# A change to a kernel

A Trainium2 kernel in raw Bass. Each change is traced through the code before it is run; then its result is given, and at the end why.

## The inputs

From the reference program:

~~~python
D_MODEL = 1024
BATCH = 1
SEQ = 256
DEPTH = 2
D_FF = 2816
FFN_RESID = 0.5
EPS = 1e-6
GM_WIDTH = 512
GM_GROUPS = 4
GM_GROUP_DIM = GM_WIDTH // GM_GROUPS
GM_CHUNK = 128
MLA_HEADS = 8
MLA_Q_RANK = 384
MLA_KV_RANK = 256
MLA_NOPE = 64
MLA_ROPE = 32
MLA_QK_DIM = MLA_NOPE + MLA_ROPE
MLA_V = 64
MLA_WIDTH = MLA_HEADS * MLA_V
ROPE_THETA = 10000.0
Q_BLOCK = 128
SSD_HEADS = 8
SSD_HEAD_DIM = 64
SSD_INNER = SSD_HEADS * SSD_HEAD_DIM
SSD_GROUPS = 2
SSD_STATE = 128
SSD_CONV = 4
SSD_CHUNK = 128
SSD_CONV_DIM = SSD_INNER + 2 * SSD_GROUPS * SSD_STATE
N_BRANCH = 3
BRANCH_WIDTH = 512
IN_WIDTHS = (2 * GM_WIDTH, MLA_Q_RANK, MLA_KV_RANK, MLA_ROPE, SSD_INNER, SSD_CONV_DIM, SSD_HEADS, N_BRANCH * D_MODEL)
IN_COLS = sum(IN_WIDTHS)
IN_OFFSETS = tuple(int(v) for v in np.cumsum(IN_WIDTHS)[:-1])
GRID_W = 64
CTX_LEN = 256
N_MIXERS = 4
MIX_RET, MIX_NAT, MIX_POOL, MIX_SWA = 0, 1, 2, 3
N_RET = len(range(MIX_RET, DEPTH, N_MIXERS))
NEG_INF = -1e30
ROPE_BASE = 10000.0
def setup_inputs(seed=0):
    out = dict(first_inputs(seed))
    for name, value in second_inputs(seed + 1).items():
        if name != "x":
            out[name + "_2"] = value
    return out
def setup_inputs(seed=0):
    import zlib
    import numpy as np
    out = dict(_drawn_inputs(seed))
    spreads = {}
    factors = {'gm_v_norm': 7.884,
     'mla_q_norm': 8.0,
     'mla_kv_norm': 6.185,
     'mla_q_gain': 8.0,
     'mla_k_gain': 8.0,
     'ssd_conv_b': 3.112,
     'b_mod_2': 6.347,
     'norm_g_2': 8.0,
     'ret_gn_g_2': 8.0,
     'nat_rpb_2': 64.0,
     'final_norm_g_2': 8.63}
    for name, (base, spread) in spreads.items():
        noise = np.random.default_rng([zlib.crc32(name.encode()), seed]).standard_normal(out[name].shape)
        drawn = base * np.exp(spread * noise) if base else spread * noise
        out[name] = jnp.asarray(drawn.astype(out[name].dtype))
    for name, factor in factors.items():
        out[name] = (out[name] * factor).astype(out[name].dtype)
    return out
~~~

## The kernel

This version passes the check below. Parts that the changes do not touch are left out, as marked.

~~~python
from contextlib import ExitStack
import concourse.bass as bass
from concourse import mybir
F32 = mybir.dt.float32
F32R = mybir.dt.float32r
I32 = mybir.dt.int32
ALU = mybir.AluOpType
ACT = mybir.ActivationFunctionType
AX = mybir.AxisListType.X
P = 128
D = 1024
KD = D // P
# ... lines 13 to 15 left out
KF = DFF // P
# ... lines 17 to 29 left out
NRAW = 3
NSPLIT = 4
# ... lines 32 to 45 left out
    if name in (("f1", 0), ("last",)) or t != last_tile(name):
# ... lines 47 to 62 left out
C_IDENT, C_U, C_CAUSAL, C_ONES, C_NAT, C_FREQ, C_FLIP, C_END = (
# ... lines 64 to 88 left out
        self.bank_of, self.freed, self.params = {}, {}, 16
        self.held, self.units = {}, dict.fromkeys(RINGS, 0)
# ... lines 91 to 108 left out
    def inc(self, stage, *key, also=(), frees=None):
        name = f"{self.name}_{KIND.get((self.name, stage), stage)}"
        n = self.l.count[name] = self.l.count.get(name, 0) + 1
        for event in ((stage, *key), *also):
            self.l.events[event] = (name, n)
        if frees is not None:
            self.l.freed[frees] = (name, n)
        return self.l.sem(name), 1
    def at(self, *event):
        return self.l.value(event)
# ... lines 119 to 121 left out
    def add(self, key, src, kt, n, by_columns=False):
# ... lines 123 to 132 left out
class Modulation:
    def __init__(self, slabs, w):
        self.halves, self.loads, self.steps, self.sums, self.rows, self.turns, self.columns = [], {}, {}, {}, {}, {}, {}
        for name, parts in MOD_PARTS.items():
            first, base = slabs.index[name, "gate", 0], len(self.halves)
            point = [mod_point(name, len(parts), i) for i in range(KD * len(parts))]
            for i, at in enumerate(point):
                c, k = parts[i // KD], i % KD
                q = base + i // 2
                if k % 2 == 0:
                    l, part = divmod(c, PARTS)
                    src = w["w_mod_2"][l][P * k:P * k + 2 * P, D * part:D * part + D]
# ... lines 145 to 207 left out
        for i, part in enumerate("qk"):
            s.add(("r" + part, h), rows(m, 0, KD, 1024 * i + 256 * h, 256), KD, 256, by_columns=True)
        for i, part in enumerate("vg"):
# ... lines 211 to 217 left out
    for i, part in enumerate("qk"):
# ... lines 219 to 227 left out
def build(nc, w, consts, out, known):
    slabs = plan(w)
    mods = Modulation(slabs, w)
    with ExitStack() as ctx:
# ... lines 232 to 247 left out
        cols = place("cols", [P, 4, P])
# ... lines 249 to 261 left out
        xT = {512: (place("xTh", [P, KD, 512], F32R), place("xTl", [P, KD, 512], F32R))}
        xT256 = place("xT256", [P, KD, 2, 256], F32R, off=R0)
        xT[256] = xT256[:, :, 0, :], xT256[:, :, 1, :]
# ... lines 265 to 272 left out
        rowt = arena("rowt", [P, 4, P], 24 * KB)
# ... lines 274 to 347 left out
        ident = cst[:, C_IDENT:C_IDENT + P]
        upper = cst[:, C_U:C_U + P]
        ones = cst[:, C_ONES:C_ONES + P]
        banks = ctx.enter_context(nc.psum_tensor("bank", [P, BANKS, 512], F32))
        bank = [banks[:, i, :] for i in range(BANKS)]
# ... lines 353 to 355 left out
        def unit(*key):
            return bank[L.known.bank_of[key]] if L.known else bank[0]
# ... lines 358 to 368 left out
        def row_loads():
# ... lines 370 to 384 left out
            yield rowt[CC + 8:CC + 16, 2, :], w["c_ctx_2"].rearrange("(k p) -> k p", p=P)
        ROWS = (114, 104, 88, 72)
# ... lines 387 to 393 left out
        def view(tile, key):
            _, _, kt, n, _ = slabs.items[slabs.index[key]]
            return tile[:, 0:kt * n].rearrange("p (k n) -> p k n", n=n)
        def part_views(key, part):
            i = slabs.part_index[key, part]
            _, _, k0, kt, c0, n = slabs.parts[i]
            src = view(raw[slabs.index[key] % NRAW], key)[:, k0:k0 + kt, c0:c0 + n]
            hi, lo = (t[i % NSPLIT][:, 0:kt * n].rearrange("p (k n) -> p k n", n=n) for t in (whi, wlo))
            return src, hi, lo
        def pieces_of(src):
            return src if isinstance(src, tuple) else (src,)
# ... lines 405 to 412 left out
        def _(sp):
            e = Signals(L, "sp")
            def slab_range(a, b):
                for s in range(a, b):
                    key, src, _, _, _ = slabs.items[s]
                    if s >= NRAW:
                        old, _, _, _, parts = slabs.items[s - NRAW]
                        sp.wait_ge(*e.at("hi", old, parts - 1))
                        sp.wait_ge(*e.at("lo", old, parts - 1))
                    c0 = 0
                    for piece in pieces_of(src):
# ... lines 424 to 426 left out
                    for q in mods.loads.get(s, ()):
# ... lines 428 to 430 left out
                        if name not in (("f1", 0), ("f1", 1), ("g1", 0)) and n < 2:
                            sp.wait_ge(*e.at("turn", name, KD - 1))
                        sp.dma_start(mraw[q % 2][:, :, :], part).then_inc(mod_landed[q % 2], 16)
            for t in range(2):
                sp.dma_start(X[:, t, :], w["x"][0, t * P:(t + 1) * P, :]).then_inc(L.sem(f"x{t}_landed"), 16)
                for n in range(2):
                    L.events["X", ("f1", 0), t, n] = (f"x{t}_landed", 16)
            sp.dma_start(cst[:, 0:P], consts["cst"][:, 0:P]).then_inc(L.sem("ident_landed"), 16)
            dst, src = next(row_loads())
            sp.dma_start(dst, src).then_inc(L.sem("gains_landed"), 16)
# ... lines 441 to 453 left out
        def _(pe):
            e = Signals(L, "pe")
            def new(*key, ring="all"):
                u = RINGS[ring][L.units[ring] % len(RINGS[ring])]
                L.units[ring] += 1
                L.bank_of[key] = u
                if u in L.held:
# ... lines 461 to 469 stand in the diff
                if (name, at) in mods.sums:
                    c = mods.sums[name, at]
                    pe.wait_ge(*e.at("mod_step", c, KD - 1))
                    ps = new("modp", c, ring=ring)
                    for half in range(2):
                        for who in range(2):
                            o = 64 * half + 32 * who
                            m = pe.matmul(ps[o:o + 32, :], ones[:, 0:32], macc[c % 2][:, who if who in whos_of(c) else 0, 512 * half:512 * half + 512],
                                          start=True, stop=True, skip_group_check=True)
                    m.then_inc(*e.inc("modp", c))
                if (name, at) in mods.turns:
                    c = mods.turns[name, at]
                    pe.wait_ge(*e.at("modrow", c))
                    ps = new("modtp", c, ring=ring)
                    for j in range(4):
                        m = pe.transpose(ps[:, j * P:(j + 1) * P], modrow[:, j * P:(j + 1) * P], ident)
                    m.then_inc(*e.inc("modtp", c))
            def split_ready(key, part):
                pe.wait_ge(*e.at("hi", key, part))
                pe.wait_ge(*e.at("lo", key, part))
                return part_views(key, part)[1:]
            def feature_major_arriving(key, T, units, xh, xl, norm, ring):
# ... lines 492 to 506 stand in the diff
                                m.then_inc(*e.inc(*units[mc % len(units)], also=also))
                            else:
                                m.then_inc(*e.inc(*also[0]))
            def mm_high(ps, k, wh):
                x = xT256[:, k, :, :].rearrange("p a t -> p (a t)")
                pe.matmul(ps[:, :], wh[:, k, :], x, start=k == 0, stop=False, skip_group_check=True)
            def mm_low(ps, k, wl):
                return pe.matmul(ps[:, 256:512], wl[:, k, :], xT256[:, k, 0, :], start=False, stop=k == KD - 1,
                                 skip_group_check=True)
            def feature_pairs(key, u, norm=None):
                w, ps = {}, {}
                def begun(mc):
                    pe.wait_ge(*e.at("hi", key, mc))
                    w[mc] = part_views(key, mc)[1:]
                    ps[mc] = new(*u, mc, ring="pairs")
                if norm:
                    order = [(0, 0), (0, 1), (1, 0), (1, 1)] + [(mc, k) for k in range(2, KD) for mc in range(2)]
                    for mc, k in order:
                        if mc == 0:
                            pe.wait_ge(*e.at("xT", norm, k))
                        if mc not in w:
                            begun(mc)
                        mm_high(ps[mc], k, w[mc][0])
                for mc in range(2):
                    if not norm:
                        begun(mc)
                        for k in range(KD):
                            mm_high(ps[mc], k, w[mc][0])
                    pe.wait_ge(*e.at("lo", key, mc))
                    for k in range(KD):
                        m = mm_low(ps[mc], k, w[mc][1])
                    if mc == 0:
                        m.then_inc(*e.inc("used", key, mc))
                    else:
                        m.then_inc(*e.inc(*u, also=[("used", key, mc)]))
            def feature_major(key, T, units, xh, xl, norm=None, ring="all"):
                if norm:
                    feature_major_arriving(key, T, units, xh, xl, norm, ring)
                    return
                u = 0
                for mc in range(2):
                    wh, wl = split_ready(key, mc)
                    if T == 512 or mc == 0:
                        ps = new(*units[u], ring=ring)
                    o = 0 if T == 512 else mc * 256
                    for k in range(KD):
                        m = mm3(ps[:, o:o + T], wh[:, k, :], wl[:, k, :], xh[:, k, 0:T], xl[:, k, 0:T],
                                k == 0, k == KD - 1)
                    if T == 512 or mc == 1:
                        m.then_inc(*e.inc(*units[u], also=[("used", key, mc)]))
                        u += 1
                    else:
                        m.then_inc(*e.inc("used", key, mc))
            def rows_by(key, name, ps, xh, xl, k0, total, parts=None, hidden=None, norm=None, ring="all"):
                tiles = sorted(ps)
                for part in parts or range(slabs.items[slabs.index[key]][4]):
                    if hidden:
                        pe.wait_ge(*e.at(*hidden(k0)))
                    wh, wl = split_ready(key, part)
                    kt, n = wh.shape[1], wh.shape[2]
                    last = k0 + kt == total
                    for t in tiles:
                        if ps[t] is None:
# ... lines 570 to 578 stand in the diff
                        m.then_inc(*e.inc("used", key, part))
                    k0 += kt
                return k0
            def rows_by_tile(keys, name, ps, xh, xl, k0, total, ring="all", ahead_of_tile=lambda t: None):
                tiles = sorted(ps)
                for t in tiles:
                    ahead_of_tile(t)
                    if ps[t] is None:
                        ps[t] = new(*name, t, ring=ring)
                    k = k0
                    for key in keys:
                        for part in range(slabs.items[slabs.index[key]][4]):
                            if t == tiles[0]:
                                wh, wl = split_ready(key, part)
                            else:
                                wh, wl = part_views(key, part)[1:]
                            for i in range(wh.shape[1]):
                                m = mm3(ps[t][:, 0:wh.shape[2]], xh[:, k, t * P:(t + 1) * P], xl[:, k, t * P:(t + 1) * P],
                                        wh[:, i, :], wl[:, i, :], k == 0, k == total - 1)
                                k += 1
                            used = [("used", key, part)] if t == tiles[-1] else []
                            if k == total:
                                m.then_inc(*e.inc(*name, t, also=used))
                            elif used:
                                m.then_inc(*e.inc("used", key, part))
            def token_major(keys, name, tiles, xh, xl, by_tile=0, ring="all", norm=None, ahead_of_tile=lambda t: None):
                ps = dict.fromkeys(tiles)
                total = sum(slabs.items[slabs.index[k]][2] for k in keys)
                k0 = 0
                for key in keys[:len(keys) - by_tile]:
                    k0 = rows_by(key, name, ps, xh, xl, k0, total, norm=norm, ring=ring)
                if by_tile:
                    rows_by_tile(keys[len(keys) - by_tile:], name, ps, xh, xl, k0, total, ring, ahead_of_tile)
            def turn_in(name, T):
# ... lines 613 to 617 left out
                for tiles in groups:
                    for half in range(2):
                        ks = range(4 * half, 4 * half + 4)
                        if len(ps) < KD:
                            ps += [new("turn", name, k, ring="turns" if T == 256 or name == ("g1", 0) else "all") for k in ks]
                        for t in tiles:
                            if half == 0 and t in (order[0], order[-1]):
                                o = order[-1] * P
                                for _ in range(KEEP_BUSY[name][0 if t == order[0] else 1]):
                                    pe.transpose(ps[0][:, o:o + P], ident, ident)
                            for k in ks:
                                pe.wait_ge(*e.at("xn", name, t, scaled_part(name, t, k)))
                                for _ in range(1 + (KEEP_BUSY[name][2] if t == order[-1] and k == KD - 1 else 0)):
                                    m = pe.transpose(ps[k][:, t * P:(t + 1) * P], xn[:, t, k * P:(k + 1) * P], ident)
                                if t == order[-1]:
                                    m.then_inc(*e.inc("turn", name, k))
            def turn_y(name, src, chunks, T, ready, ring="all"):
                per = 512 // T
                for u in range((chunks + per - 1) // per):
                    ps = new("ty", name, u, ring=ring)
                    for j in range(per):
# ... lines 639 to 641 left out
                        for t in tiles_of(T):
                            pe.wait_ge(*e.at(*ready, t))
                            m = pe.transpose(ps[:, j * T + t * P:j * T + (t + 1) * P],
                                             src[:, t, c * P:(c + 1) * P], ident)
                    m.then_inc(*e.inc("ty", name, u))
            def gate_row(l):
                pe.wait_ge(*e.at("gcol", l))
                ps = new("growp", l)
                m = pe.transpose(ps[0:48, 0:P], gcol, ident)
                m.then_inc(*e.inc("growp", l))
            def ffn(name, T):
                turn_in(name, T)
                L.units["pairs"] = 0
                if name == ("g1", 0):
                    L.units["all"] = 0
                for g in range(GROUPS):
                    for half, part in enumerate(("gate", "up")):
                        if g == 9 and half == 1 and name in GATES_OF:
                            gate_row(GATES_OF[name])
                        first = name if g + half == 0 else None
                        if T == 256:
                            feature_pairs((name, part, g), (part, name, g), first)
                        else:
                            feature_major((name, part, g), T, [(part, name, g, i) for i in range(2)], *xT[T], norm=first)
                        if name == ("f1", 0) and g + half == 0:
# ... lines 667 to 669 left out
                      hl[:, 0:KF * T].rearrange("p (k t) -> p k t", t=T))
                ring = "downs" if T == 256 else "all"
                for n in range(2):
                    ps = dict.fromkeys(tiles_of(T))
                    k0 = 0
                    for d in range(6 if n == 0 else 4):
                        k0 = rows_by((name, "down", n, d), ("down", name, n), ps, *hv, k0, KF,
# ... lines 677 to 695 stand in the diff
                nm = ("mx", l)
                def project(name, units, norm=None, ring="all"):
                    token_major([((name, l), 0), ((name, l), 1)], units, range(2), *xT[256], norm=norm, ring=ring)
                def gate_banks(br, n):
                    return {t: new("gp", l, br, n, t, ring="long" if br else "all") for t in range(2)}
                def gate_part(br, n, ps, part):
                    rows_by((("g", l, br, n), part // 2), ("gp", l, br, n), ps, *xT[256], 2 * part, 8, (part % 2,))
# ... lines 703 to 709 left out
                def scan_sums(c):
                    pe.wait_ge(*e.at("daU", l, c))
                    for h2 in range(2):
                        ps = new("csb", l, c, h2, ring="values" if c else "all")
                        m = pe.matmul(ps[:, :], ones, E_[:, 4 * h2:4 * h2 + 4, :], start=True, stop=True)
                        m.then_inc(*e.inc("csb", l, c, h2))
                    ps = new("csp", l, c, ring="turned" if c else "all")
# ... lines 717 to 719 left out
                    ps = new("cbp", l, c, ring="turned" if c else "all")
# ... lines 721 to 724 left out
                def scan_inside(c):
                    pe.wait_ge(*e.at("MT", l, c))
                    ps = new("yd", l, c, ring="short" if c else "all")
# ... lines 728 to 731 left out
                def head_turned(h):
# ... lines 733 to 735 left out
                    ps = new("qkt", l, h, ring="short")
                    for i in range(2):
                        for t in range(2):
                            m = pe.transpose(ps[0:QK, 256 * i + t * P:256 * i + (t + 1) * P],
                                             qk[:, t, 8 * i + h, :], ident)
                    m.then_inc(*e.inc("qkt", l, h))
                def attention(i):
                    if -1 <= i < HEADS - 1:
                        head_turned(i + 1)
                    if 0 <= i < HEADS:
                        h = i
                        pe.wait_ge(*e.at("qkT", l, h))
                        ps, a = new("sc", l, h, ring="short"), qkT[h % 3]
# ... lines 749 to 751 left out
                    if 1 <= i <= HEADS:
                        h = i - 1
                        pe.wait_ge(*e.at("pr", l, h))
                        ps = new("ptp", l, h, ring="short")
                        for j in range(3):
                            m = pe.transpose(ps[:, j * P:(j + 1) * P], pr[:, h % 2, j * P:(j + 1) * P], ident)
                        m.then_inc(*e.inc("ptp", l, h))
                    if 2 <= i < HEADS + 2:
                        h = i - 2
                        pe.wait_ge(*e.at("pT", l, h))
                        ps, a = new("op", l, h, ring="short"), pT[h % 2]
# ... lines 763 to 768 left out
                L.units["pairs"] = 0
# ... lines 770 to 783 left out
                for k in range(2):
                    wh, wl = split_ready(("kv", l), k)
                    for n, t in ps:
                        m = mm3(ps[n, t][:, :], ckTh[:, k, t * P:(t + 1) * P], ckTl[:, k, t * P:(t + 1) * P],
                                wh[:, 0, n * 512:(n + 1) * 512], wl[:, 0, n * 512:(n + 1) * 512], k == 0, k == 1)
                        if k == 1:
                            also = [("used", ("kv", l), 1)] if n + t == 2 else []
                            m.then_inc(*e.inc("kvp", l, n, t, also=also))
# ... lines 792 to 958 left out
            def pair_scores(i):
                p, t = divmod(i, 2)
                ps = [new("nsp", i, s, ring="short") for s in range(2)]
# ... lines 962 to 967 left out
            def pair_turned(i):
                for s in range(2):
                    pe.wait_ge(*e.at("nps", i, s))
                    ps = new("nptp", i, s, ring="turned")
                    for j in range(4):
                        m = pe.transpose(ps[:, j * P:(j + 1) * P], npr[i % 4][:, s, j * P:(j + 1) * P], ident)
                    m.then_inc(*e.inc("nptp", i, s))
            def pair_attended(p):
# ... lines 976 to 980 left out
                ps = new("nop", p, ring="values")
                for j in range(4):
                    for s in range(2):
                        m = pe.matmul(ps[64 * s:64 * s + 64, 0:256], nv[:, j, (2 * p + s) * 64:(2 * p + s) * 64 + 64],
                                      npT[p % 2][:, s, j, :], start=j == 0, stop=j == 3, skip_group_check=True)
# ... lines 986 to 988 left out
            token_major([(("nv", 1), 0), (("nv", 1), 1)], ("nvp", 1), range(4), *xT[512], ring="long")
            nw = {}
            for i in range(2, 20):
# ... lines 992 to 995 left out
                if i == 17:
                    pe.wait_ge(*e.at("yn", 3))
                    nw[0] = {t: new("nwp", 0, t, ring="short") for t in range(2)}
                    rows_by((("nw", 0), 0), ("nwp", 0), nw[0], *xT[256], 0, 8)
                if i == 18:
                    nw[1] = {t: new("nwp", 1, t, ring="short") for t in range(2)}
                    rows_by((("nw", 1), 0), ("nwp", 1), nw[1], *xT[256], 0, 8, (0,))
                if i >= 5 and i % 2:
                    pair_attended((i - 5) // 2)
            rows_by((("nw", 1), 0), ("nwp", 1), nw[1], *xT[256], 2, 8, (1,))
            pe.wait_ge(*e.at("yn", 7))
            rows_by((("nw", 0), 1), ("nwp", 0), nw[0], *xT[256], 4, 8)
            rows_by_tile([(("nw", 1), 1)], ("nwp", 1), nw[1], *xT[256], 4, 8)
            ffn(("g2", 1), 256)
        FIRST = {(f, l): ((f, l), "gate", 0) for f in ("f1", "f2", "g1", "g2") for l in range(DEPTH)}
# ... lines 1011 to 1013 left out
        def first_slab(until, name):
            if name in FIRST:
                until(slabs.part_index[FIRST[name], 1])
# ... lines 1017 to 1027 left out
            else:
                ahead(until, (name, "down", n, d))
        @block.scalar
        def _(act):
            e = Signals(L, "act")
            split = [0]
            def until(s):
                while split[0] <= min(s, len(slabs.parts) - 1):
# ... lines 1036 to 1042 stand in the diff
                    if i >= NSPLIT:
                        act.wait_ge(*e.at("used", *slabs.parts[i - NSPLIT][0:2]))
                    nc.scalar.activation(hi, src, ACT.Copy).then_inc(*e.inc("hi", key, part))
            A = nc.scalar.activation
            squared = []
            def squares(name, t, n):
                act.wait_ge(*e.at("X", name, t, n))
                if squared:
# ... lines 1051 to 1058 left out
            def norm(name, T):
# ... lines 1060 to 1071 left out
                if name == ("g2", 0):
# ... lines 1073 to 1078 left out
                    first_slab(until, name)
                    scaled(3)
                    return
                if name == ("f1", 0):
# ... lines 1083 to 1096 left out
                first_slab(until, name)
                scaled(scales.pop())
            def turned(name, T, gain, bias):
                xTh = xT[T][0]
                act.wait_ge(*e.at("aff", name))
                if not bias:
                    for k in range(KD):
# ... lines 1104 to 1111 stand in the diff
                    for who in range(T // 256):
                        m = A(xn[:, 2 * who:2 * who + 2, k * P:(k + 1) * P],
                              unit("turn", name, k)[:, 256 * who:256 * who + 256].rearrange("p (t c) -> p t c", c=P),
                              ACT.Identity, scale=gain(k, who), bias=bias(k, who))
                    m.then_inc(*e.inc("xv", name, k, frees=("turn", name, k)))
            def turned_y(name, chunks, T, dst, gain=None):
                per = 512 // T
# ... lines 1119 to 1146 left out
            def short_hidden(name):
# ... lines 1148 to 1150 left out
                for g in range(GROUPS):
# ... lines 1152 to 1157 left out
                    if name == ("f1", 0):
# ... lines 1159 to 1166 left out
            def ffn(name, T, nxt):
                if T == 256:
                    short_hidden(name)
                for g in range(GROUPS if T == 512 else 0):
# ... lines 1171 to 1180 left out
                    for i in range(T // 256):
# ... lines 1182 to 1184 left out
                        if name in MOD_PARTS and g == 7 and i == 0:
                            act.wait_ge(*e.at("mod_step", MOD_PARTS[name][-1], KD - 1))
# ... lines 1187 to 1202 left out
            def parameters(g):
                if g == 0:
                    act.wait_ge(*e.at("cols_copied", 2))
                    A(scc[:, :, 0], cols[:, 2, CC:CC + 8], ACT.Silu).then_inc(*e.inc("scc_half", 0))
                    A(scc[:, :, 1], cols[:, 2, CC + 8:CC + 16], ACT.Silu).then_inc(*e.inc("scc"))
# ... lines 1208 to 1376 left out
            for dst, src in list(row_loads())[1:GAIN_LOADS]:
                act.dma_start(dst, src).then_inc(L.sem("norms_landed"), 16)
# ... lines 1379 to 1514 left out
        def _(dve):
# ... lines 1516 to 1522 left out
            def until(s):
                while split[0] <= min(s, len(slabs.parts) - 1):
                    key, part = slabs.parts[split[0]][0:2]
                    split[0] += 1
                    src, hi, lo = part_views(key, part)
                    dve.wait_ge(*e.at("hi", key, part))
                    nc.vector.tensor_tensor(lo, src, hi.bitcast(F32), ALU.subtract).then_inc(*e.inc("lo", key, part))
            V = nc.vector
            TT, TS, STT = V.tensor_tensor, V.tensor_scalar, V.scalar_tensor_tensor
            def sumsq(dst, a, junk):
                return V.tensor_tensor_reduce(junk, a, a, 1.0, 0.0, ALU.mult, ALU.add, dst)
            def rstd_asked(name, src, n, width):
                TS(src, src, 1.0 / width, EPS, ALU.mult, ALU.add).then_inc(*e.inc("ms", name))
            def rstd(name, src, n, width):
                rstd_asked(name, src, n, width)
                dve.wait_ge(*e.at("rstd", name))
            def squares(name, t, n):
                dve.wait_ge(*e.at("X", name, t, n))
                a = stripe(X, n, t)
                link(V.tensor_tensor_reduce(junk_v[:, :], a, a, 1.0 / D, 0.0, ALU.mult, ALU.add,
# ... lines 1543 to 1552 left out
            def context_squares():
                nm = ("g1", 0)
                dve.wait_ge(L.sem("ctx_landed"), 16)
                V.memset(small[:, 2:4], 0.0).then_inc(*e.inc("ctx_ready", also=[
# ... lines 1557 to 1562 left out
            def norm(name, T, rows=None, tiles=4):
                def scaled(t):
                    if t % 2 and (name, t) != (("g1", 0), 3) and name not in (("g2", 0), ("f1", 0)):
# ... lines 1566 to 1572 left out
                if name == ("g2", 0):
# ... lines 1574 to 1584 left out
                    first_slab(until, name)
                    return
                if name == ("f1", 0):
                    squares(name, 0, 1)
                    for t in order:
                        mean_square(name, t)
                    dve.wait_ge(*e.at("first_cols"))
                    V.tensor_copy(cols[:, 0, 0:16], unit("first_cols")[:, 0:16])\
                        .then_inc(*e.inc("cols_copied", "first", also=[("aff", name)], frees=("first_cols",)))
# ... lines 1594 to 1602 stand in the diff
                    if name == ("g1", 0) and t == 2:
                        dve.wait_ge(*e.at("used", (("f2", 1), "down", 1, 3), 1))
                    if scales and name in BEHIND_DOWN:
                        scaled(scales.pop())
                    if rows and t < tiles:
                        rows(t)
                    if t % 2 == 0 and t < tiles:
# ... lines 1610 to 1615 left out
                if T == 512:
                    first_slab(until, name)
            def turned(name, T, gain, bias):
                xTh, xTl = xT[T]
                if bias:
                    def low(k):
                        dve.wait_ge(*e.at("xhv", name, k))
                        TT(tc(xTl, k), xn[:, 0:T // P, k * P:(k + 1) * P], tc(xTh, k).bitcast(F32), ALU.subtract)\
                            .then_inc(*e.inc("xT", name, k))
                    tc = lambda x, k: x[:, k, :].rearrange("p (t c) -> p t c", c=P)
                    for k in range(KD):
                        dve.wait_ge(*e.at("xv", name, k))
                        V.tensor_copy(tc(xTh, k), xn[:, 0:T // P, k * P:(k + 1) * P]).then_inc(*e.inc("xhv", name, k))
                        if k != 1:
                            low(max(k - 1, 0))
                    low(KD - 1)
                    first_slab(until, name)
                    return
                for k in range(KD):
                    dve.wait_ge(*e.at("xh", name, k))
                    STT(xTl[:, k, :], unit("turn", name, k)[:, 0:256], gain(k, 0), xTh[:, k, :].bitcast(F32),
                        ALU.mult, ALU.subtract).then_inc(*e.inc("xT", name, k, frees=("turn", name, k)))
                    if k == (1 if name[0] == "mx" else KD - 1):
                        first_slab(until, name)
# ... lines 1640 to 1657 left out
            def mod_half(name, at, who):
                for c, k, q in mods.steps.get((name, at), ()):
# ... lines 1660 to 1668 left out
                    if who:
                        m.then_inc(*e.inc("mod_step", c, k, also=[("mod_read", q)] if k % 2 else []))
                if who:
                    mod_columns(name, at)
            def mod_steps(name, at):
                for c, k, q in mods.steps.get((name, at), ()):
# ... lines 1675 to 1684 left out
                    m.then_inc(*e.inc("mod_step", c, k, also=[("mod_read", q)] if k % 2 else []))
# ... lines 1686 to 1711 left out
            def summed(dst, low, part, name, g, kept, stage):
# ... lines 1713 to 1715 left out
                TT(dst.rearrange("p (m t) -> p m t", m=2), halves_of(part, name, g)[0],
                   low.rearrange("p (m t) -> p m t", m=2), ALU.add).then_inc(*e.inc(stage, name, g))
                L.freed[(part, name, g, 0)] = L.events[(stage, name, g)]
            def short_hidden(name):
                def low(g):
# ... lines 1721 to 1724 left out
                for g in range(GROUPS):
                    ahead(until, (name, "gate", g))
                    if name == ("f1", 0):
                        parameters(g)
                    mod_half(name, 2 * g, 0)
                    if g:
                        low(g - 1)
# ... lines 1732 to 1742 left out
                low(GROUPS - 1)
            def ffn(name, T, l=0, j=0, whos=(), nxt=None):
# ... lines 1745 to 1782 left out
                for n in range(2):
                    for d in range(6):
                        down_ahead(until, name, n, d)
                        mod_steps(name, 22 + 6 * n + d)
                        if n == 1 and d == 1:
                            first_squares(nxt, NEXT_T[nxt])
                            if nxt == ("g1", 0):
                                context_squares()
                    if n == 0:
                        for t in tiles_of(T):
# ... lines 1793 to 1803 stand in the diff
                link(TS(a, cst[:, C_FREQ:C_FREQ + 16], bsum[:, 4 + t:5 + t], None, ALU.mult))
                link(TS(r, a, 1.0 / TWO_PI, None, ALU.mult))
                link(TS(r, r, 12582912.0, None, ALU.add))
                link(TS(r, r, -12582912.0, None, ALU.add))
                for c in (TP1, TP2, TP3):
                    link(STT(a, r, -c, a, ALU.mult, ALU.add))
                link(TS(cs16[:, t, 1, :], a, -1.0, None, ALU.mult))
                link(TT(cs16[:, t, 1, :], cs16[:, t, 1, :], a, ALU.min))
                link(TS(cs16[:, t, 1, :], cs16[:, t, 1, :], TWO_PI / 4, None, ALU.add))
                TS(a, a, 3.1415925, -3.1415925, ALU.min, ALU.max).then_inc(*e.inc("angles"))
            def log1p(x, s, y, q):
                link(TS(s, x, 2.0, None, ALU.add))
                link(V.reciprocal(s, s))
# ... lines 1817 to 1823 left out
            def parameters(g):
# ... lines 1825 to 1827 left out
                elif g == 1:
                    dve.wait_ge(L.sem("small_landed"), L.all_smalls())
                    link(V.tensor_copy(bsum[:, 4:6], bsum[:, 0:2].bitcast(I32)))
# ... lines 1831 to 1854 left out
            def mixers(l, rows):
# ... lines 1856 to 1875 left out
                def convolution(i):
                    dve.wait_ge(*e.at("xr", l, i))
                    for tap in range(4):
                        for ch in (2 * i, 2 * i + 1):
                            wc = col(1, CVW + 32 * l + 8 * tap + ch)
                            src = xr[:, ch, tap:tap + 256]
# ... lines 1882 to 1944 left out
                def merge(br, n):
                    for t in range(2):
# ... lines 1947 to 1952 left out
                        else:
# ... lines 1954 to 1956 left out
                            TT(stripe(merged, n, t), tmp[:, t, :], stripe(merged, n, t), ALU.add)\
                                .then_inc(*e.inc("merged", l, br, n, t, also=[("mg", l, n, t)] if br == 2 else []))
# ... lines 1959 to 1961 left out
                def scan_differences(c):
# ... lines 1963 to 1968 left out
                    V.tensor_copy(csc, unit("csp", l, c)[:, 0:16]).then_inc(*e.inc("csc", l, c, frees=("csp", l, c)))
# ... lines 1970 to 1974 left out
                    for h2 in range(2):
# ... lines 1976 to 1978 left out
                        m.then_inc(*e.inc("diff_half", l, c, h2, also=[("diff", l, c)], frees=("csb", l, c, h2)))
# ... lines 1980 to 2014 left out
                def attention(i, key, part):
# ... lines 2016 to 2027 left out
                    if 2 <= i < HEADS + 2:
# ... lines 2029 to 2034 left out
                        m.then_inc(*e.inc("yb_head", l, h, also=[("yb", l, 0), ("yb", l, 1)], frees=("op", l, h)))
# ... lines 2036 to 2167 left out
            def rotated(part, dst, h):
# ... lines 2169 to 2181 left out
                m.then_inc(*e.inc("rope", h, part, also=[("rqk", h)], frees=("r" + part + "p", h, 0)))
# ... lines 2183 to 2283 left out
            def step(i):
# ... lines 2285 to 2298 left out
                if 1 <= i < 17:
                    o = 128 + 16 * ((i - 1) % 4)
                    dve.wait_ge(*e.at("npr", i - 1, 1))
                    V.reciprocal(small[:, o + 6:o + 8], small[:, o + 4:o + 6]).then_inc(*e.inc("nrs", i - 1))
# ... lines 2303 to 2359 left out
        def _(pool):
            e = Signals(L, "pool")
            minus_half = bsum[:, 8:9]
            def rstd(name, dst, src, n):
                pool.wait_ge(*e.at("ms", name))
                nc.gpsimd.tensor_tensor(dst, src, minus_half.to_broadcast([P, n]), ALU.pow).then_inc(*e.inc("rstd", name))
# ... lines 2366 to 2370 left out
            def small_loads():
                n = 0
                def first(dst, src):
                    pool.dma_start(dst, src).then_inc(L.sem("small_landed"), 16)
# ... lines 2375 to 2396 left out
            for dst, src in loads:
                pool.dma_start(dst, src).then_inc(L.sem("params_landed"), 16)
# ... lines 2399 to 2401 left out
            for l in range(DEPTH):
# ... lines 2403 to 2405 left out
                pool.wait_ge(*e.at("turn", ("mx", l), KD - 1))
# ... lines 2407 to 2409 left out
                pool.wait_ge(*e.at("modtp", MOD_PARTS["f1", l][-1]))
# ... lines 2411 to 2484 left out
def constants():
# ... lines 2486 to 2494 left out
    first = np.clip(c - 8, 0, 48)
# ... lines 2496 to 2509 left out
def kernel(**inputs):
# ... lines 2511 to 2526 left out
    _, ledger = written(None)
    nc, _ = written(ledger)
    r = _run(nc, [arrays], core_ids=[0])
    return r.results[0]["out_dram"]
~~~

## The check

Each version is built for the chip and then run in the instruction-level simulator with its race detector on. The run must end, and the outputs must be finite and agree with the reference within bounds. A version can fail by a data race, a semaphore race, a deadlock, NaN or inf, wrong values, a read of memory that it has not written, or a refusal by the build. The simulator fills memory that was never written with NaN and refuses most reads of bytes that still belong to an earlier tile.

## Change 1, to the kernel above

~~~diff
--- before.py
+++ after.py
@@ -461,9 +461,11 @@
                     pe.wait_ge(*L.reader_of(L.held[u]))
                 L.held[u] = key
                 return bank[u]
-            def mm3(ps, lh, ll, rh, rl, start, stop):
+            def mm3(ps, lh, ll, rh, rl, start, stop, low=None):
                 pe.matmul(ps, lh, rh, start=start, stop=False, skip_group_check=True)
                 pe.matmul(ps, lh, rl, start=False, stop=False, skip_group_check=True)
+                if low:
+                    pe.wait_ge(*e.at(*low))
                 return pe.matmul(ps, ll, rh, start=False, stop=stop, skip_group_check=True)
             def mod_sums(name, at, T):
                 ring = "mods" if T == 256 else "all"
@@ -492,15 +494,21 @@
                 w = {0: split_ready(key, 0)}
                 held = [new(*u, ring=ring) for u in units]
                 for k in range(KD):
-                    pe.wait_ge(*e.at("xT", norm, k))
+                    pe.wait_ge(*e.at("xhv", norm, k))
                     for mc in range(2):
                         if mc not in w:
                             w[mc] = split_ready(key, mc)
                         wh, wl = w[mc]
                         o = 0 if len(units) == 2 else mc * 256
                         clears = k == 0 and (mc == 0 or len(units) == 2)
-                        m = mm3(held[mc % len(units)][:, o:o + T], wh[:, k, :], wl[:, k, :], xh[:, k, 0:T], xl[:, k, 0:T],
-                                clears, k == KD - 1)
+                        ps = held[mc % len(units)][:, o:o + T]
+                        pe.matmul(ps, wh[:, k, :], xh[:, k, 0:T], start=clears, stop=False, skip_group_check=True)
+                        pe.matmul(ps, wl[:, k, :], xh[:, k, 0:T], start=False, stop=False, skip_group_check=True)
+                    pe.wait_ge(*e.at("xT", norm, k))
+                    for mc in range(2):
+                        o = 0 if len(units) == 2 else mc * 256
+                        m = pe.matmul(held[mc % len(units)][:, o:o + T], w[mc][0][:, k, :], xl[:, k, 0:T], start=False,
+                                      stop=k == KD - 1, skip_group_check=True)
                         if k == KD - 1:
                             also = [("used", key, mc)]
                             if len(units) == 2 or mc == 1:
@@ -570,9 +578,10 @@
                             ps[t] = new(*name, t, ring=ring)
                         for k in range(kt):
                             if norm and t == tiles[0]:
-                                pe.wait_ge(*e.at("xT", norm, k0 + k))
+                                pe.wait_ge(*e.at("xh", norm, k0 + k))
                             m = mm3(ps[t][:, 0:n], xh[:, k0 + k, t * P:(t + 1) * P], xl[:, k0 + k, t * P:(t + 1) * P],
-                                    wh[:, k, :], wl[:, k, :], k0 + k == 0, k0 + k == total - 1)
+                                    wh[:, k, :], wl[:, k, :], k0 + k == 0, k0 + k == total - 1,
+                                    ("xT", norm, k0 + k) if norm and t == tiles[0] else None)
                         if last:
                             m.then_inc(*e.inc(*name, t, also=[("used", key, part)] if t == tiles[-1] else []))
                     if not last:
@@ -677,19 +686,19 @@
                                      hidden=(lambda k: ("hidden", name, k // 2, T // 256 - 1)) if n == 0 else None, ring=ring)
                         mod_sums(name, 22 + 6 * n + d, T)
                 rows_by_tile([(name, "down", 1, d) for d in (4, 5)], ("down", name, 1), ps, *hv, k0, KF, ring=ring)
-            def turn_rows(i):
-                ps = new("cols", i, ring="params")
-                m = pe.transpose(ps[:, 0:ROWS[i]], rowt[0:ROWS[i], i, :], ident[0:ROWS[i], 0:ROWS[i]])
-                m.then_inc(*e.inc("cols", i))
             def turn_parameters():
                 pe.wait_ge(L.sem("cst_landed"), 16)
                 pe.wait_ge(L.sem("params_landed"), L.all_params())
                 pe.wait_ge(L.sem("norms_landed"), 16 * (GAIN_LOADS - 1))
+                ps = new("cols", ring="params")
                 for i in (1, 2, 3, 0):
-                    turn_rows(i)
+                    m = pe.transpose(ps[:, i * P:i * P + ROWS[i]], rowt[0:ROWS[i], i, :], ident[0:ROWS[i], 0:ROWS[i]])
+                m.then_inc(*e.inc("cols"))
             pe.wait_ge(L.sem("ident_landed"), 16)
+            first_columns = new("first_cols")
+            for _ in range(12):
+                pe.transpose(first_columns[:, P:2 * P], ident, ident)
             pe.wait_ge(L.sem("gains_landed"), 16)
-            first_columns = new("first_cols")
             m = pe.transpose(first_columns[:, 0:16], rowt[0:16, 0, :], ident[0:16, 0:16])
             m.then_inc(*e.inc("first_cols"))
             def mixers(l):
@@ -1036,7 +1045,7 @@
                     i = split[0]
                     key, part = slabs.parts[i][0:2]
                     split[0] += 1
-                    if i == 0:
+                    if i < 2:
                         continue
                     src, hi, _ = part_views(key, part)
                     act.wait_ge(*arrival(key))
@@ -1104,8 +1113,6 @@
                         act.wait_ge(*e.at("turn", name, k))
                         A(xTh[:, k, :], unit("turn", name, k)[:, 0:256], ACT.Copy, scale=gain(k, 0))\
                             .then_inc(*e.inc("xh", name, k))
-                        if name == ("f1", 0) and k == 2:
-                            first_slab(until, name)
                     return
                 for k in range(KD):
                     act.wait_ge(*e.at("turn", name, k))
@@ -1594,9 +1601,10 @@
                     for t in order:
                         scaled(t)
                     key = slabs.items[0][0]
-                    src, hi, _ = part_views(key, 0)
                     dve.wait_ge(*arrival(key))
-                    V.tensor_copy(hi, src).then_inc(*e.inc("hi", key, 0))
+                    for part in range(2):
+                        src, hi, _ = part_views(key, part)
+                        V.tensor_copy(hi, src).then_inc(*e.inc("hi", key, part))
                     dve.wait_ge(*e.at("cols_copied", "first"))
                     return
                 for t in order:
@@ -1793,11 +1801,11 @@
                             rows(t, 0)
                 return rows
             def columns(i):
-                dve.wait_ge(*e.at("cols", i))
+                dve.wait_ge(*e.at("cols"))
                 also = [("aff", (n, l)) for n in ("f1", "mx", "f2") for l in range(DEPTH)][1:] if i == 0 else []
                 first = 16 if i == 0 else 0
-                V.tensor_copy(cols[:, i, first:ROWS[i]], unit("cols", i)[:, first:ROWS[i]])\
-                    .then_inc(*e.inc("cols_copied", i, also=also, frees=("cols", i)))
+                V.tensor_copy(cols[:, i, first:ROWS[i]], unit("cols")[:, i * P + first:i * P + ROWS[i]])\
+                    .then_inc(*e.inc("cols_copied", i, also=also, frees=("cols",) if i == 0 else None))
             def angles(t):
                 a = cs16[:, t, 0, :]
                 r = small[:, 144:160]
~~~

### Trace

1. Hunks in order.
 - `mm3` gains `low`, a PE wait placed before the third matmul.
 - `feature_major_arriving` waits `xhv` first, issues the two products that read `xh`, then waits `xT` for the `xl` product.
 - `rows_by` waits `xh` and hands `("xT", norm, k0 + k)` to `mm3`.
 - `turn_parameters` puts four transposes in one bank, key `("cols",)`, with one increment.
 - `first_cols` is allocated earlier, with 12 transposes into its columns 128:256.
 - ACT `until` skips i = 0 and 1; the `k == 2` call of `first_slab` goes.
 - DVE `norm` converts parts 0 and 1 of slab 0.
 - `columns` reads slices of the one bank and frees it only at i = 0.

2. Is `ll` read before its producer in `mm3`? In `rows_by`, the call passes `lh = xh[k]`, `ll = xl[k]`, `rh = wh`, `rl = wl`. Matmul 1 reads xh and wh, matmul 2 reads xh and wl, and matmul 3 reads xl and wh. The wait on `xT` sits just before matmul 3. The weights were already waited for by `split_ready`. For t = 0, k = 0: wait xh 0, two matmuls, wait xT 0, third. For t = 1 there is no wait, but PE has already passed both waits for that k, and each covers all 256 tokens, as `xTh[:, k, :]` and `xTl[:, k, :]` are written whole. At k = 7 the pattern is the same.

3. Does event `("xh", norm, k)` exist? ACT `turned` without bias has `.then_inc(*e.inc("xh", name, k))` after writing `xTh[:, k, :]`. The printed `norm` passage into `rows_by` is `project` in `mixers`, where `nm = ("mx", l)`. The DVE no-bias branch tests `name[0] == "mx"`, so mx takes the path that increments `xh`. Lines 770 to 783, which hold the actual calls, are left out.

4. Does `("xhv", norm, k)` exist for `feature_major_arriving`? It comes from DVE `turned` with bias: `V.tensor_copy(tc(xTh, k), xn...)` then inc `xhv`. The printed caller is `ffn` with T = 512 (T = 256 goes to `feature_pairs`, which still waits `xT`). That the T = 512 norms take the bias path is supported by ACT's bias branch, `for who in range(T // 256)`. The form with one unit and T = 256 has no printed caller with a norm, so nothing printed asks for a missing event.

5. Can the new split of waits block DVE? DVE order: xhv 0, low 0, xhv 1, xhv 2, low 1, ..., xhv 7, low 6, low 7. PE order: xhv 0, xT 0, xhv 1, xT 1, up to 7. No DVE step there waits for these matmuls. The weights for part 1 come from `first_slab(until, name)` in DVE `norm` when `T == 512`, ahead of `turned`. No cycle.

6. Accumulation in `feature_major_arriving`. With two units, each bank gets start at k = 0 on its first matmul. With one unit, `clears` is true only for mc = 0. The first_mm clears the whole bank's bits, so mc = 1's first matmul at columns 256 on overwrites, and its second adds. The xl product for mc = 0 then adds after mc = 1's matmuls, which touched disjoint columns and cleared nothing. The sum is the same three products, reordered. At k = 7 `m` is the last matmul of that mc; PE completes matmuls in program order, so `("used", key, 0)` on the xl matmul of mc = 0 also covers the earlier wlo read. The shorter wait in `used` for mc = 1 is likewise the last read.

7. One bank for four parameter transposes. Offsets are 0, 128, 256, 384 with widths 114, 104, 88, 72; the last ends at 456, inside 512 columns. Each output has 128 partitions, since the input is `rowt[0:ROWS[i], i, :]`. A later start clears bits, not data, and nothing accumulates. Only the last transpose (i = 0) increments, and in-order completion covers the other three. DVE waits `("cols",)` each time, so it never reads the bank while PE still transposes into it: no bank collision there.

8. Is the bank released too early? `frees=("cols",) if i == 0 else None` makes the release the increment of `columns(0)`. If i = 0 came before another i, PE could overwrite unread columns. The calls, in lines 1825 to 1827, are left out. The old PE order was 1, 2, 3, 0, and each old copy waited for its own i. The release is safe if `columns(0)` is the last copy; the printed lines neither show it nor contradict it. This stays the main unseen point. Names: `unit("cols")` looks up `("cols",)`, which is what `new("cols", ring="params")` stores.

9. The early transposes. They read `ident`, after `pe.wait_ge(L.sem("ident_landed"), 16)`, a one-DMA semaphore. They write columns 128:256 of the bank; the real result goes to 0:16 with its own increment, which DVE waits for before reading `[:, 0:16]`. The allocation keeps its place in the ring, as no other `new` stands between. The extra columns are never read, and the next user waits for the DVE release.

10. Slab 0 conversion on DVE. `range(2)` matches the two parts of a feature slab, and `part_index[FIRST[name], 1]` names the second. DVE waits `arrival(key)` once, the same slab's arrival, then writes whi[0] and whi[1]. Both are first uses among NSPLIT = 4, so no `used` wait is due. Whether whi[1] shares bytes with an early buffer is in left-out placement lines.
 `("hi", key, 0)` and `("hi", key, 1)` are now both DVE counts. ACT no longer registers part 1 because `i < 2` continues after `split[0] += 1`, so no double writer exists. tensor_copy into F32R in SBUF is the form part 0 already used.

11. The removed call on ACT only reached `until(1)`, which would now do nothing. Later calls start from split 0, skip two, and do part 2. Do DVE's lows still come? DVE `turned` for f1 calls `first_slab` at k = 7; its `until` waits hi 0 and 1, already produced on its own queue, and computes both lows. PE `feature_pairs` needs hi at the start and lo only after the high products, and the DVE xT steps do not wait on it. No cycle.
 For part 5, ACT waits `used` of part 1, which follows PE's wait on DVE's hi 1; the write order on whi[1] is closed. For raw[0], sp waits hi and lo of part 1, and DVE's part 0 precedes them.

12. Weighing. Every traced access has its wait. The riskiest new access is `rows_by` reading xTh before xTl is ready; `pe.wait_ge(*e.at(*low))` closes it for the low half and the `xh` wait for the high half. Residual doubt lies in the order of the `columns` calls and in unseen callers. The forecast is that the version passes.

Verdict before the run: it passes the check (chance of passing: 84 in 100).

### Result

The version passed the check. It also gave the right result on a Trainium2 chip.

## Why change 1 passed

A near version failed with a data race:

~~~text
PsumBankConflict: PSUM bank conflict (core 0): DVE READ(bank) and the earlier PE WRITE(bank) both use PSUM bank 6, partitions 0-31, and nothing orders them: the earlier instruction is PE instruction #75 and engine DVE is only synchronized with PE instructions through #72.
Prior Instruction I-1634 :  PE Matmult out=[dt.float32@bank_set+3072:[[4096, 128], [1, 114]]] in=[dt.float32@cst_60_set:[[592, 114], [1, 114]], dt.float32@rowt_78_set:[[512, 114], [1, 128]]] start_tensor_calc=True stop_tensor_calc=True is_transpose=True tile_size=(128, 128) tile_position=(0, 0)  update:S[pe_turned]++1
[cut]
~~~

From that version to this one:

~~~diff
--- before.py
+++ after.py
@@ -694,5 +694,5 @@
                 for i in (1, 2, 3, 0):
                     m = pe.transpose(ps[:, i * P:i * P + ROWS[i]], rowt[0:ROWS[i], i, :], ident[0:ROWS[i], 0:ROWS[i]])
-                    m.then_inc(*e.inc("cols", i))
+                m.then_inc(*e.inc("cols"))
             pe.wait_ge(L.sem("ident_landed"), 16)
             first_columns = new("first_cols")
@@ -1802,5 +1802,5 @@
                 return rows
             def columns(i):
-                dve.wait_ge(*e.at("cols", i))
+                dve.wait_ge(*e.at("cols"))
                 also = [("aff", (n, l)) for n in ("f1", "mx", "f2") for l in range(DEPTH)][1:] if i == 0 else []
                 first = 16 if i == 0 else 0
~~~

The weak place is the bank that all four parameter transposes now share. PE writes it in the order 1, 2, 3, 0, at columns 128, 256, 384 and 0, ending at 456 of 512. The byte ranges are disjoint, but the Trainium skill's PSUM page says to guard PSUM by bank and quadrant, not by address, because a PE write beside a VectorE read of one bank raises an error.

The passing version has a single `m.then_inc(*e.inc("cols"))` after the loop, and every `columns(i)` waits `e.at("cols")`. The skill says matmuls complete in program order, so that one increment covers all four writes before DVE's first read.

The near version incremented inside the loop with `e.inc("cols", i)`, and DVE waited only for its own i. Its message names a DVE read of bank 6 against PE instruction #75, a `[1, 114]` output at offset 3072, which is 6 × 512: the i = 0 transpose. DVE was synchronized through #72. Counting back from #75 through the order 1, 2, 3, 0, #72 is likely the i = 1 transpose, so DVE read slice 1 while the other three writes could still be running.

Release is separate: `frees=("cols",) if i == 0 else None` is right only if `columns(0)` runs last.

The trace in hindsight. The forecast was right. Step 7 decided it: one increment after the last transpose, awaited before every read, named as what prevents a bank collision. Its numbers recount: widths 114, 104, 88, 72, and 384 + 72 = 456. Step 12 ranked the early `xTh` read in `rows_by` as the riskiest access, although the near version's fault lay in the shared bank. Step 8 rested on the left-out calls of `columns`; the pass settles that the release came late enough. Steps 3, 4 and 10 left callers and the placement of `whi[1]` open, and the pass shows no fault there. The chip run also gave the right result.

To carry over. When several PE outputs with separate banks and signals are packed into one PSUM bank and quadrant, check that the first read by another engine waits for the last write to that bank and quadrant, not just for the write of the slice it reads, unless PE waits for that read before its later writes there.
